# Two-layer transformer: differential attention, gated recurrence, spatial gating and routed experts

A Trainium2 kernel in raw Bass, and a series of changes to it. Each change is traced through the code, then its result is given.

Each engine runs its own instruction stream, and hand-counted semaphores are the only order between them. After a set-up that loads constants and computes the conditioning rows, every stream loops over two layers: projection units on PE, a level-by-level bidirectional scan, attention, an output projection with layer norm, and a routed expert stage. SP streams weights into slots, Act evacuates PSUM and issues loads and stores, GPSIMD does scatters and gathers, and Vector does most elementwise work. Sixteen experts each take 128 rows, and up to nine overflow blocks run only where `nov > j`, with Else branches that keep the semaphore counts equal. The combine gathers expert rows from exp_dram through posi, and the next layer starts when x_ready rises.

## The inputs

The reference program's inputs, by name, type and shape:

~~~text
x_prompt: float32 [1, 128, 1024]
x_sample: float32 [1, 512, 1024]
c: float32 [1, 1024]
cache_k: float32 [1, 2, 128, 4, 2, 64]
cache_v: float32 [1, 2, 128, 4, 128]
state_hgrn: float32 [1, 2, 2, 4, 64, 64]
c_ctx: float32 [1024]
w_ada: float32 [2, 1024, 6144]
b_ada: float32 [2, 6144]
w_in: float32 [2, 1024, 3584]
w_out: float32 [2, 1024, 1024]
diff_lambda: float32 [2, 4, 64]
attn_norm_g: float32 [2, 128]
mlp_ln_g: float32 [2, 256]
mlp_ln_b: float32 [2, 256]
w_spatial: float32 [2, 4, 128, 128]
b_spatial: float32 [2, 4, 128]
hgrn_lb: float32 [2, 2, 256]
hgrn_norm_g: float32 [2, 256]
ln_g: float32 [2, 2, 1024]
ln_b: float32 [2, 2, 1024]
w_router: float32 [1024, 16]
router_bias: float32 [16]
w_gate: float32 [2, 16, 1024, 512]
w_up: float32 [2, 16, 1024, 512]
w_down: float32 [2, 16, 512, 1024]
~~~

## The kernel

This version passes the check below. Parts that the changes do not touch are left out, as marked.

~~~python
import math
from contextlib import ExitStack
import concourse.bass as bass
from concourse import mybir
from concourse.alu_op_type import AluOpType as ALU
ACT = mybir.ActivationFunctionType
AXX = mybir.AxisListType.X
F32 = mybir.dt.float32
I32 = mybir.dt.int32
U8 = mybir.dt.uint8
P = 128
D = 1024
DEPTH = 2
NT = 5
T = NT * P
KD = D // P
NIN = 3584
HA = 4
DQ = 64
SCALE = DQ ** -0.5
HC = 4
LEVELS = [64, 32, 16, 8, 4, 2, 1]
NL = len(LEVELS)
GB = 4
NE = 16
DFF = 512
OVB = 9
NB = NE + OVB
NEG = 1e30
ALPHA = (2 * DEPTH) ** 0.25
EPS = 1e-5
W = 512
SLOT = KD * W
COLS = {"F": 2304, "Q": 2816, "I": 2048, "G": 3328, "UV": 1536, "VA": 1024, "KA": 512, "QA": 0}
N_PJ, N_PJA, N_PJV, N_TR = 45, 25, 20, 30
C_ID, C_TRI, C_W4, C_W16, C_E128, C_J, C_TOK, C_COS, C_SIN, C_SCAN, C_END = (
    0, 128, 384, 388, 404, 420, 429, 434, 690, 946, 1591)
def nth(l, per, n):
    return l * per + n
def loadsA(l, j, uses):
    return l * (192 if j == 2 else 176) + (128 + 16 * uses + (16 if j == 2 else 0))
def lam_init(l):
    return 0.8 - 0.6 * math.exp(-0.3 * l)
def build_program(nc, A):
    with ExitStack() as ctx:
        def sb(name, shape, dt=F32):
            return ctx.enter_context(nc.sbuf_tensor("sb_" + name, shape, dt))
        def sem(name):
            return ctx.enter_context(nc.semaphore(name))
        def dram(name, shape):
            return nc.dram_tensor(name, shape, F32, kind="Internal").ap()
# ... lines 52 to 67 left out
        psum = ctx.enter_context(nc.psum_tensor("psum", [P, 4096], F32))
        ident = cst[:, C_ID:C_ID + P]
        ar = arena
        def view(off, n, pattern=None, **kw):
            v = ar[:, off:off + n]
            return v.rearrange(pattern, **kw) if pattern else v
        HG = 5120
# ... lines 75 to 77 left out
        BW = NT * (P + 1)
# ... lines 79 to 86 left out
        AT = view(HG + 12825, 2560, "p (r h t) -> p r h t", r=2, h=2)
        AT2 = view(HG + 12825, 2560)
        S = view(HG + 15385, 1792, "p (r s e) -> p r s e", r=2, s=7)
# ... lines 90 to 119 left out
        def slotA(j):
            return wA[:, j * SLOT:(j + 1) * SLOT]
        def slotB(j):
            return ar[:, wB + j * SLOT:wB + (j + 1) * SLOT]
        def bank(i, n=512):
            return psum[:, i * 512:i * 512 + n]
# ... lines 126 to 129 left out
        def sm(n):
            o[0] += n
            return small[:, o[0] - n:o[0]]
# ... lines 133 to 153 left out
        novi = ismall[:, 36:37]
        bexi = ismall[:, 40:40 + OVB]
        R = [view(25884 + 80 * i, 80, "p (t e) -> p t e", t=NT) for i in range(12)]
        R9 = view(25884 + 960, OVB * NE, "p (j e) -> p j e", j=OVB)
        R9s = view(25884 + 960 + 144, OVB)
        lamb = view(12288, DEPTH * 4 * 64, "p (l f d) -> p l f d", l=DEPTH, f=4)
        maskf = view(14336, (2 * NL + 1) * P, "p (m t) -> p m t", m=2 * NL + 1)
        lamp = view(13312, DEPTH * 2 * 64, "p (l f d) -> p l f d", l=DEPTH, f=2)
        x_in, consts, lam_in = sem("x_in"), sem("consts"), sem("lam_in")
        bias_in = sem("bias_in")
        cond_ready, ada_mm, ada_free = sem("cond_ready"), sem("ada_mm"), sem("ada_free")
        ada_ready, mod_out = sem("ada_ready"), sem("mod_out")
        zero_ready, zero_out = sem("zero_ready"), sem("zero_out")
# ... lines 167 to 198 left out
        y_stored = [sem("y_stored0"), sem("y_stored1")]
        ov_w, ov_g, ov_pe, ov_act, ov_dve, ov_st = (
            sem("ov_w"), sem("ov_g"), sem("ov_pe"), sem("ov_act"), sem("ov_dve"), sem("ov_st"))
        cmb_in = [sem("cmb_in0"), sem("cmb_in1")]
        cmb_used = sem("cmb_used")
        out_k, out_v, out_s, out_y = sem("out_k"), sem("out_v"), sem("out_s"), sem("out_y")
        passed = {e.engine: sem("passed_" + nm) for nm, e in (
            ("sp", nc.sync), ("pe", nc.tensor), ("act", nc.scalar), ("gp", nc.gpsimd), ("dve", nc.vector))}
        PRE = 2
        def until(eng, signal, n):
            eng.wait_ge(signal, n)
            eng.sem_inc(passed[eng.engine], 1)
        def in_block(l, c0, w=W):
            return bass.AP(A["w_in"].tensor, l * (D * NIN) + c0, [[NIN, P], [P * NIN, KD], [1, w]])
        def out_block(l, c0):
            return bass.AP(A["w_out"].tensor, l * (D * D) + c0, [[D, P], [P * D, KD], [1, W]])
        def gate_up(name, l, e):
            return bass.AP(A[name].tensor, (l * NE + e) * (D * DFF), [[DFF, P], [P * DFF, KD], [1, DFF]])
        def down(l, e):
            return bass.AP(A["w_down"].tensor, (l * NE + e) * (D * DFF), [[D, P], [P * D, 4], [1, D]])
        def rows(name, off, n):
            return bass.AP(A[name].tensor, off, [[0, P], [1, n]])
        def mod_rows(l, m, n):
            return bass.AP(mod_dram.tensor, l * (12 * D) + m * D, [[0, P], [6 * D, 2], [1, n * D]])
        def s3(v, k=KD):
            return v.rearrange("p (k c) -> p k c", k=k)
        block = ctx.enter_context(nc.Block())
        @block.sync
        def _(sp):
            sp.dma_start(condT[:], A["condT"]).then_inc(bias_in, 16)
            sp.dma_start(mrow, bass.AP(A["b_ada"].tensor, 0, [[0, 2], [1, DEPTH * 6 * D]])).then_inc(bias_in, 16)
            with sp.Fori(0, DEPTH) as la:
                with sp.Fori(0, 4) as i:
                    for j in range(3):
                        until(sp, ada_mm, la * 12 + i * 3 + j + 1)
                        src = bass.AP(A["w_ada"].tensor, la * (6 * D * D) + (i * (3 * W) + j * W),
                                      [[6 * D, P], [P * 6 * D, KD], [1, W]])
                        sp.dma_start(s3(slotA(j)), src).then_inc(landedA[j], 16)
            with sp.Fori(0, DEPTH) as l:
                order = ["F", "Q", "I", "UV", "VA", "KA", "QA"]
                until(sp, slots_free, l + 1)
                for b, nm in enumerate(order):
                    if b >= 3:
                        until(sp, pj_done, nth(l, N_PJ, 5 * (b - 2)))
                    dst = s3(slotA(b % 3))
                    if nm == "I":
                        sp.dma_start(dst[:, :, 0:256], in_block(l, COLS["I"], 256)).then_inc(landedA[2], 16)
                        sp.dma_start(dst[:, :, 256:512], in_block(l, COLS["G"], 256)).then_inc(landedA[2], 16)
                    else:
                        sp.dma_start(dst, in_block(l, COLS[nm])).then_inc(landedA[b % 3], 16)
                for half in range(2):
                    b = 7 + half
                    until(sp, pj_done, nth(l, N_PJ, 5 * (b - 2)))
                    sp.dma_start(s3(slotA(b % 3)), out_block(l, half * W)).then_inc(landedA[b % 3], 16)
                until(sp, pj_done, nth(l, N_PJ, N_PJ))
                with sp.Fori(0, NE // 2) as i:
                    for p in range(2):
                        slot, landed = ((slotA, landedA), (slotB, landedB))[p]
                        until(sp, gate_done, nth(l, NE, i * 2 + p + PRE - 1))
                        sp.dma_start(s3(slot(0)), gate_up("w_gate", l, i * 2 + p)).then_inc(landed[0], 16)
                        until(sp, up_done, nth(l, NE, i * 2 + p + PRE - 1))
                        sp.dma_start(s3(slot(1)), gate_up("w_up", l, i * 2 + p)).then_inc(landed[1], 16)
                        until(sp, y_done, nth(l, 2 * NE, i * 4 + 2 * p + 2))
                        sp.dma_start(s3(slot(2), 4), down(l, i * 2 + p)).then_inc(landed[2], 16)
                until(sp, y_done, nth(l, 2 * NE, 2 * NE + 2 * PRE))
                until(sp, pos_ready, l + 1)
                nov = sp.value_load(novi[0:1, :], min_val=0, max_val=OVB)
                with sp.Fori(0, OVB) as j:
                    with sp.If(nov > j):
                        until(sp, ov_pe, l * (6 * OVB) + j * 6 + 1)
                        ex = sp.value_load(bexi[0:1, bass.ds(j, 1)], min_val=0, max_val=NE - 1)
                        sp.dma_start(s3(slotA(0)), gate_up("w_gate", l, ex)).then_inc(ov_w, 16)
                        sp.dma_start(s3(slotA(1)), gate_up("w_up", l, ex)).then_inc(ov_w, 16)
                        sp.dma_start(s3(slotA(2), 4), down(l, ex)).then_inc(ov_w, 16)
                        until(sp, ov_w, l * (48 * OVB) + j * 48 + 48)
                    with sp.Else():
                        sp.sem_inc(ov_w, 48)
            until(sp, x_ready, DEPTH + 1)
            sp.dma_start(A["y"].rearrange("(t p) d -> p t d", p=P), x[:]).then_inc(out_y, 16)
            until(sp, out_y, 16)
            until(sp, out_k, 16 * DEPTH)
            until(sp, out_v, 16 * DEPTH)
            until(sp, out_s, 128 * DEPTH)
        @block.tensor
        def _(pe):
            pe.sem_inc(ada_mm, 3)
            pe.wait_ge(cond_ready, 1)
            pe.wait_ge(consts, 16 * 5)
            with pe.Fori(0, 4 * DEPTH) as i:
                for j in range(3):
# ... lines 289 to 301 left out
            with pe.Fori(0, DEPTH) as l:
                pe.wait_ge(x_ready, l + 1)
                def tile_transposes(n, chunks):
                    for half in range(2):
                        if n > 0:
                            pe.wait_ge(tr_evac, nth(l, N_TR, 2 * n - 1 + half))
                        for q in range(4):
                            mm = pe.transpose(bank(6 + half)[:, q * P:(q + 1) * P], chunks[4 * half + q], ident)
                        mm.then_inc(tr_done, 1)
# ... lines 311 to 314 left out
                def bank_free(n):
                    if 3 <= n < N_PJA + 3:
                        pe.wait_ge(pjA, nth(l, N_PJA, n - 2))
                    elif n >= N_PJA + 3:
                        pe.wait_ge(pjV, nth(l, N_PJV, n - 2 - N_PJA))
                def landed(b):
                    pe.wait_ge(landedA[b % 3], loadsA(l, b % 3, b // 3 + 1))
                def features_unit(b, c):
                    w, n = s3(slotA(b % 3)), 5 * b + c
                    bank_free(n)
                    for cc_ in ([c] if c < 4 else range(4)):
                        out, tok = ((bank(n % 3), slice(P, T)) if c < 4
                                    else (bank(n % 3)[:, cc_ * P:(cc_ + 1) * P], slice(0, P)))
                        for k in range(KD):
                            mm = pe.matmul(out, w[:, k, cc_ * P:(cc_ + 1) * P], hT[:, k, tok],
                                           start=k == 0, stop=k == KD - 1)
                    mm.then_inc(pj_done, 1)
                def tokens_unit(b, t):
                    w, n = s3(slotA(b % 3)), 5 * b + t
                    bank_free(n)
                    for k in range(KD):
                        mm = pe.matmul(bank(n % 3), hT[:, k, t * P:(t + 1) * P], w[:, k, :],
                                       start=k == 0, stop=k == KD - 1)
                    mm.then_inc(pj_done, 1)
# ... lines 339 to 342 left out
                def U(h):
                    return psum[:, (3 + 2 * h) * 512:(3 + 2 * h) * 512 + T]
# ... lines 345 to 408 left out
                def rope_transposes(u):
                    bk = bank(7 if u % 2 else 6)
                    pe.wait_ge(r_ready, nth(l, 10, u + 1))
                    if u >= 2:
                        pe.wait_ge(r_evac, nth(l, 10, u - 1))
                    for q in range(4):
                        mm = pe.transpose(bk[:, q * P:(q + 1) * P], nat[:, u % 2, q * P:(q + 1) * P], ident)
                    mm.then_inc(r_tr, 1)
# ... lines 417 to 423 left out
                def region(n):
                    return psum[:, (n % 2) * 1536:(n % 2) * 1536 + 1280]
                def keys(t):
                    return (640, 768, [5]) if t == 0 else (0, 640, list(range(5)))
# ... lines 428 to 486 left out
                for t in range(NT):
                    pe.wait_ge(h_ready, nth(l, 2 * NT, NT + t + 1))
                    tile_transposes(2 * NT + t, [hh[:, t % 2, k * P:(k + 1) * P] for k in range(KD)])
                    pe.wait_ge(tr_evac, nth(l, N_TR, 4 * NT + 2 * t + 2))
                    for k in range(KD):
                        mm = pe.matmul(bank(3)[:, t * NE:(t + 1) * NE], hTt[:, k, :], rw[:, k, :],
# ... lines 493 to 495 left out
                M = R[0]
# ... lines 497 to 507 left out
                def gather_transposed(p, src, s0, s1):
                    for half in range(2):
                        for q in range(4):
                            k = 4 * half + q
                            mm = pe.transpose(bank(6 + half)[:, q * P:(q + 1) * P], src[:, k * P:(k + 1) * P], ident)
                        mm.then_inc(s0 if half == 0 else s1, 1)
# ... lines 514 to 555 left out
                with pe.Fori(0, OVB) as j:
                    with pe.If(nov > j):
                        pe.wait_ge(ov_g, l * (16 * OVB) + j * 16 + 16)
                        for half in range(2):
                            for q in range(4):
# ... lines 561 to 576 left out
                            for k in range(4):
                                mm = pe.matmul(bank(4 + half), aT[0][:, k, :],
                                               s3(slotA(2), 4)[:, k, half * W:(half + 1) * W],
                                               start=k == 0, stop=k == 3)
                            mm.then_inc(ov_pe, 1)
                    with pe.Else():
                        pe.drain()
                        pe.sem_inc(ov_pe, 6)
                pe.drain()
                pe.sem_inc(slots_free, 1)
        @block.scalar
        def _(act):
            act.dma_start(cst[:], A["cst"]).then_inc(consts, 16)
            act.dma_start(maskf, A["masks"]).then_inc(consts, 16)
            act.dma_start(rw[:], A["w_router"].rearrange("(k p) e -> p k e", p=P)).then_inc(consts, 16)
            act.dma_start(rbias[:], rows("router_bias", 0, NE)).then_inc(consts, 16)
            act.dma_start(lbt, A["lbT"]).then_inc(consts, 16)
            act.dma_start(lamb, bass.AP(A["diff_lambda"].tensor, 0, [[0, P], [1, DEPTH * 256]])
                          .rearrange("p (l f d) -> p l f d", l=DEPTH, f=4)).then_inc(lam_in, 16)
            act.dma_start(x[:], A["x"].rearrange("(t p) d -> p t d", p=P)).then_inc(x_in, 16)
            act.wait_ge(bias_in, 32)
            act.activation(condT[:], condT[:], ACT.Silu).then_inc(cond_ready, 1)
            act.wait_ge(lbs_ready, 1)
            act.activation(lbx, lbx, ACT.Exp)
            act.activation(lams, lams, ACT.Exp).then_inc(lb_exp, 1)
            act.wait_ge(zero_ready, 2)
            act.dma_start(idt_dram.rearrange("(b r) o -> b (r o)", r=P), zrow).then_inc(zero_out, 16)
            act.dma_start(exp_dram[NE * P:, :].rearrange("(b r) d -> r b d", r=P),
                          yb[0].unsqueeze(1).to_broadcast([P, OVB, D])).then_inc(zero_out, 16)
            act.wait_ge(ada_ready, 1)
            act.dma_start(mod_dram.rearrange("l y d -> y l d"),
                          mrow.rearrange("y (l d) -> y l d", l=DEPTH)).then_inc(mod_out, 16)
            act.wait_ge(mod_out, 16)
            act.wait_ge(zero_out, 32)
            with act.Fori(0, DEPTH) as l:
                act.wait_ge(x_ready, l + 1)
                act.dma_start(ishift.rearrange("p y m d -> p y (m d)"), mod_rows(l, 0, 2)).then_inc(m01_in, 16)
                act.dma_start(gate_mod[:], mod_rows(l, 2, 1)).then_inc(m2_in, 16)
                act.dma_start(ag, rows("attn_norm_g", l * 128, 128)).then_inc(prm_in, 16)
                act.dma_start(hg, rows("hgrn_norm_g", l * 256, 256)).then_inc(prm_in, 16)
                act.dma_start(mg, rows("mlp_ln_g", l * 256, 256)).then_inc(prm_in, 16)
                act.dma_start(mb, rows("mlp_ln_b", l * 256, 256)).then_inc(prm_in, 16)
                act.dma_start(wsT.rearrange("p g i -> p (g i)"), bass.AP(A["wsT"].tensor, l * (P * 512), [[512, P], [1, 512]])).then_inc(prm_in, 16)
                act.dma_start(bsT, bass.AP(A["bsT"].tensor, l * (P * 4), [[4, P], [1, 4]])).then_inc(prm_in, 16)
                def tile_evac(n, dst):
                    for half in range(2):
                        act.wait_ge(tr_done, nth(l, N_TR, 2 * n + half + 1))
                        act.activation(dst[:, 4 * half:4 * half + 4, :],
                                       bank(6 + half).rearrange("p (k t) -> p k t", k=4), ACT.Copy).then_inc(tr_evac, 1)
                for t in range(NT):
                    tile_evac(t, hT[:, :, t * P:(t + 1) * P])
                def unit_ready(n):
                    act.wait_ge(pj_done, nth(l, N_PJ, n + 1))
                    return bank(n % 3)
                for b, dst, fn in ((0, kf, ACT.Sigmoid), (1, qf, ACT.Copy)):
                    for c in range(5):
# ... lines 633 to 635 left out
                        else:
                            a = act.activation(dst[:, :, 0:P], pb.rearrange("p (c t) -> p c t", c=4), fn)
                        a.then_inc(pjA, 1)
                plan = [(0, [10, 11, 12, 13, 14]), (2, [15, 16]), (1, [17, 18]), (3, [19])]
                for ci, (c, units) in enumerate(plan):
# ... lines 641 to 648 left out
                    for n in units:
# ... lines 650 to 653 left out
                        else:
                            a = act.activation(uv[:, t, :], pb, ACT.Gelu_apprx_tanh)
                        a.then_inc(pjA, 1)
                    for j in range(NL):
                        act.wait_ge(D_ready, nth(l, 32, 8 * ci + j + 1))
                        act.activation(Eb[:, j % 2], Eb[:, j % 2], ACT.Exp).then_inc(E_ready, 1)
                    act.wait_ge(Q_ready, nth(l, 32, 8 * ci + 6))
                    act.wait_ge(K_ready, nth(l, 32, 8 * ci + 6))
                    beta = bsum[:, c, :, 1:P + 1] if c < 2 else bsum[:, c, :, 0:P]
                    act.activation(Eb[:, 1].rearrange("p (w t) -> p w t", w=NT), beta, ACT.Exp).then_inc(E_ready, 1)
# ... lines 664 to 668 left out
                    if c >= 2:
                        act.wait_ge(s_ready, nth(l, 4, ci + 1))
                        for h in range(2):
                            for dr in range(2):
                                dst = bass.AP(A["new_s"].tensor, l * 32768 + (dr * 16384 + (c - 2 + c - 2 + h) * 4096), [[64, 64], [1, 64]])
                                act.dma_start(dst, S[64 * h:64 * h + 64, dr, (1, 0)[dr], 64 * h:64 * h + 64]).then_inc(out_s, 16)
                act.wait_ge(hg_done, l + 1)
                act.wait_ge(out_s, l * 128 + 128)
                act.dma_start(kT[:, :, 0:P], bass.AP(A["kcT"].tensor, l * 65536, [[512, P], [P, 4], [1, P]])).then_inc(kv_in, 16)
                act.dma_start(vv[:, 0, :], bass.AP(A["cache_v"].tensor, l * 65536, [[512, P], [1, 512]])).then_inc(kv_in, 16)
                for t in range(NT):
                    pb = unit_ready(20 + t)
                    act.activation(vv[:, 5 if t == 0 else t, :], pb, ACT.Copy).then_inc(pjA, 1)
                act.wait_ge(pjA, nth(l, N_PJA, 21))
                act.dma_start(bass.AP(A["new_v"].tensor, l * 65536, [[512, P], [1, 512]]), vv[:, 5, :]).then_inc(out_v, 16)
                for u in range(10):
                    if u == 0:
                        act.wait_ge(r_ready, nth(l, 10, 1))
                        act.dma_start(bass.AP(A["new_k"].tensor, l * 65536, [[512, P], [1, 512]]), nat[:, 0, :]).then_inc(out_k, 16)
                    act.wait_ge(r_tr, nth(l, 10, u + 1))
                    t = u % 5
# ... lines 690 to 695 left out
                def exps(n):
                    nk = P if n < 4 else T
                    act.wait_ge(nm_ready, nth(l, 20, n + 1))
                    for m in range(2):
                        a = act.activation(Pb[:, n % 2, m, 0:nk], psum[:, (n % 2) * 1536 + m * 640:(n % 2) * 1536 + m * 640 + nk],
                                           ACT.Exp, bias=negm[:, 2 * n + m:2 * n + m + 1], scale=SCALE,
                                           accum_out=Z[:, 2 * n + m:2 * n + m + 1])
                    a.then_inc(p_ready, 1)
                exps(0)
                for n in range(20):
# ... lines 706 to 709 left out
                    if n >= 2:
                        act.wait_ge(pv_done, nth(l, 20, n - 1))
                    act.activation(pdT[:, n % 2, 0:nk], psum[:, (n % 2) * 1536:(n % 2) * 1536 + nk], ACT.Copy).then_inc(at_evac, 1)
                act.wait_ge(mix_ready, l + 1)
                act.dma_start(lnb[:, 0, :], rows("ln_g", l * 2048, D)).then_inc(ln1_in, 16)
                act.dma_start(lnb[:, 1, :], rows("ln_b", l * 2048, D)).then_inc(ln1_in, 16)
                act.dma_start(shift2.rearrange("p y m d -> p y (m d)"), mod_rows(l, 3, 2)).then_inc(m34_in, 16)
                for t in range(NT):
                    tile_evac(NT + t, hT[:, :, t * P:(t + 1) * P])
                act.wait_ge(pjV, nth(l, N_PJV, N_PJV))
                act.dma_start(gate_mod[:], mod_rows(l, 5, 1)).then_inc(m5_in, 16)
                for t in range(NT):
                    act.wait_ge(h_ready, nth(l, 2 * NT, NT + t + 1))
# ... lines 723 to 731 left out
                with act.Fori(0, NE // 2) as i:
# ... lines 733 to 741 left out
                    act.wait_ge(yA_evac, nth(l, NE, i * 2 + 2))
                    act.dma_start(bass.AP(exp_dram.tensor, i * (2 * P * D), [[D, P], [1, D]]), yb[0]).then_inc(y_stored[0], 16)
                    for half in range(2):
                        act.wait_ge(y_done, nth(l, 2 * NE, i * 4 + 3 + half + 2 * PRE))
                        if half == 0:
                            act.wait_ge(y_stored[1], l * 128 + i * 16 + 16)
                        act.activation(yb[1][:, half * W:(half + 1) * W], bank(4 + half), ACT.Copy).then_inc(yB_evac, 1)
                    act.wait_ge(yB_evac, nth(l, NE, i * 2 + 2 + 2))
                    act.dma_start(bass.AP(exp_dram.tensor, i * (2 * P * D) + P * D, [[D, P], [1, D]]), yb[1]).then_inc(y_stored[1], 16)
                until(act, y_stored[0], l * 128 + 144)
                until(act, pos_ready, l + 1)
                nov = act.value_load(novi[0:1, :], min_val=0, max_val=OVB)
                with act.Fori(0, OVB) as j:
                    with act.If(nov > j):
# ... lines 756 to 761 left out
                        act.wait_ge(ov_pe, l * (6 * OVB) + j * 6 + 7)
                        act.activation(yb[0], psum[:, 2048:3072], ACT.Copy).then_inc(ov_act, 1)
                        act.wait_ge(ov_act, l * (4 * OVB) + j * 4 + 4)
                        act.dma_start(bass.AP(exp_dram.tensor, j * (P * D) + NE * P * D, [[D, P], [1, D]]), yb[0]).then_inc(ov_st, 16)
                        until(act, ov_st, l * (16 * OVB) + j * 16 + 16)
                    with act.Else():
                        act.drain()
                        act.sem_inc(ov_act, 4)
                        act.sem_inc(ov_st, 16)
        @block.gpsimd
        def _(gp):
            gp.memset(mhalf, -0.5)
            gp.memset(zrow, 0.0).then_inc(zero_ready, 1)
            gp.memset(yb[0], 0.0).then_inc(zero_ready, 1)
            with gp.Fori(0, DEPTH) as l:
                until(gp, x_ready, l + 1)
                def inv_sqrt(n, dst, src):
                    until(gp, var_ready, nth(l, 5, n))
                    gp.tensor_scalar(dst, src, EPS, None, ALU.add)
                    gp.drain()
                    gp.tensor_tensor(dst, dst, mhalf[:, 0:dst.shape[1]], ALU.pow).then_inc(rstd_ready, 1)
                order = [0, 2, 1, 3]
                for ci, c in enumerate(order):
                    if ci % 2 == 0:
                        if ci:
                            until(gp, o_mm, nth(l, 4, 2))
                        else:
                            until(gp, tr_done, nth(l, N_TR, 10))
                        gp.memset(AT2, 0.0).then_inc(at_zero, 1)
                    until(gp, k_ready, nth(l, 4, ci + 1))
                    for j in range(1, NL + 1):
                        until(gp, E_ready, nth(l, 40, 10 * ci + j))
                        if ci or j > 1:
                            until(gp, lv_mm, nth(l, 64, 16 * ci + 2 * j - 2))
                        gp.tensor_tensor(Kb[:, j % 2], kf[:, c], Eb[:, (j - 1) % 2], ALU.mult).then_inc(K_ready, 1)
                    until(gp, E_ready, nth(l, 40, 10 * ci + (9 if c < 2 else 8)))
                    until(gp, K_ready, nth(l, 32, 8 * ci + 7))
                    gp.tensor_tensor(kf[:, c], kf[:, c], Eb[:, 0 if c < 2 else 1], ALU.mult).then_inc(K_ready, 1)
                inv_sqrt(1, rstd, mv[:, :, 1])
                inv_sqrt(2, rs, ms)
# ... lines 802 to 804 left out
                for t in range(NT):
                    for q in range(2):
                        gp.indirect_dma_start(idt_dram, bass.IndirectOffsetOnAxis(ap=posi[:, t, q:q + 1], axis=0),
                                              cst[:, C_TOK + t:C_TOK + t + 1], None).then_inc(id_scat, 16)
                until(gp, id_scat, l * 160 + 160)
                until(gp, h_stored[0], l * 48 + 48)
# ... lines 811 to 822 left out
                with gp.Fori(0, OVB) as j:
                    with gp.If(nov > j):
                        until(gp, ov_pe, l * (6 * OVB) + j * 6 + 1)
                        gp.tensor_copy(ismall[:, 62:63], ismall[:, bass.ds(j + (10 + NE), 1)])
                        gp.drain()
                        gp.indirect_dma_start(xg[0], None, tok_dram,
                                              bass.IndirectOffsetOnAxis(ap=ismall[:, 62:63], axis=0)).then_inc(ov_g, 16)
                    with gp.Else():
                        gp.dma_start(spare[0:1, bass.ds(j, 1)], idt_dram[0:1, :]).then_inc(ov_g, 16)
                    until(gp, ov_g, l * (16 * OVB) + j * 16 + 16)
                until(gp, y_stored[0], l * 128 + 144)
                until(gp, y_stored[1], l * 128 + 144)
                until(gp, ov_st, l * (16 * OVB) + 16 * OVB)
                for t in range(NT):
                    if t >= 2:
                        until(gp, cmb_used, nth(l, NT, t - 1))
                    for q, dst in enumerate((xg[t % 2], yb[t % 2])):
                        gp.indirect_dma_start(dst, None, exp_dram,
                                              bass.IndirectOffsetOnAxis(ap=posi[:, t, q:q + 1], axis=0)).then_inc(cmb_in[t % 2], 16)
                inv_sqrt(5, rstd, mv[:, :, 1])
        @block.vector
        def _(v):
            dr_ = v.drain
            def tt(out, a, b, op=ALU.mult):
                return v.tensor_tensor(out, a, b, op)
            def ts(out, a, s1, s2=None, op0=ALU.mult, op1=ALU.add):
                return v.tensor_scalar(out, a, s1, s2, op0) if s2 is None else v.tensor_scalar(out, a, s1, s2, op0, op1)
            def stt(out, a, s, b, op0, op1):
                return v.scalar_tensor_tensor(out, a, s, b, op0, op1)
            v.wait_ge(consts, 80)
            v.wait_ge(lam_in, 16)
            v.tensor_copy(masks[:], maskf)
            v.tensor_copy(lbm, lbt[:, 0, :])
            for l_ in range(1, DEPTH):
                dr_()
                tt(lbm, lbm, lbt[:, l_, :], ALU.max)
            dr_()
            tt(lbx, lbt, lbm.unsqueeze(1).to_broadcast([P, DEPTH, 4]), ALU.subtract)
# ... lines 861 to 898 left out
            with v.Fori(0, DEPTH) as l:
# ... lines 900 to 907 left out
                def modulated(dst, t, m):
                    y = 0 if t == 0 else 1
                    stt(dst, m[:, y, 1, :], 1.0, x[:, t, :], ALU.add, ALU.mult)
                    dr_()
                    return tt(dst, dst, m[:, y, 0, :], ALU.add)
                v.wait_ge(m01_in, l * 16 + 16)
                for t in range(NT):
                    if t >= 2:
                        v.wait_ge(tr_done, nth(l, N_TR, 2 * (t - 1)))
                    modulated(hin[:, t % 2, :], t, ishift).then_inc(h_ready, 1)
                dr_()
                v.wait_ge(tr_done, nth(l, N_TR, 10))
                v.memset(gpad[:, :, 0:1], 0.0)
                v.wait_ge(prm_in, nth(l, 96, 96))
                ts(ag, ag, oml_l)
                order = [0, 2, 1, 3]
                def w5(ap):
                    return ap.rearrange("p (w t) -> p w t", w=NT)
                def distance(c, j, dst):
                    m = LEVELS[j]
                    nb = P // (2 * m)
                    b0 = 1 if c < 2 else 0
                    beta = bsum[:, c, :, b0:b0 + P].rearrange("p w (b u m) -> p w b u m", b=nb, u=2)
                    out = dst.rearrange("p (w b u m) -> p w b u m", w=NT, b=nb, u=2)
                    mid = bsum[:, c, :, 1:P + 1].rearrange("p w (b u m) -> p w b u m", b=nb, u=2)[:, :, :, 0, m - 1:m]
                    midb = mid.to_broadcast([P, NT, nb, m])
                    tt(out[:, :, :, 1, :], beta[:, :, :, 1, :], midb, ALU.subtract)
                    return tt(out[:, :, :, 0, :], midb, beta[:, :, :, 0, :], ALU.subtract)
                for ci, c in enumerate(order):
                    pair, dr = c % 2, c // 2
                    if ci == 0:
                        until(v, pjA, nth(l, N_PJA, 5))
                    if ci % 2 == 0:
                        if ci:
                            until(v, o_mm, nth(l, 4, 2))
                            until(v, out_s, l * 128 + 64)
                        dr_()
                        v.memset(S2, 0.0)
                        dr_()
                        v.sem_inc(s_zero, 1)
                    dr_()
                    ts(gpad[:, :, 1:P + 1], w5(kf[:, c]), omlb[:, c:c + 1], lb[:, c:c + 1]).then_inc(f_ready, 1)
# ... lines 950 to 953 left out
                    dr_()
                    if ci:
                        v.wait_ge(K_ready, nth(l, 32, 8 * ci))
                    distance(c, 0, Eb[:, 0]).then_inc(D_ready, 1)
                    distance(c, 1, Eb[:, 1]).then_inc(D_ready, 1)
                    if ci % 2 == 0:
                        until(v, at_zero, nth(l, 2, ci // 2 + 1))
                    def take(j):
                        mk = masks[:, 0 if j == 0 else dr * NL + j, :].unsqueeze(1).to_broadcast([P, NT, P])
                        for h in range(2):
                            dr_()
                            until(v, lv_mm, nth(l, 64, 16 * ci + 2 * j + h + 1))
                            v.copy_predicated(w5(AT[:, dr, h, :]), mk,
                                              w5(psum[:, (3 + 2 * h) * 512:(3 + 2 * h) * 512 + T])).then_inc(lv_acc, 1)
                    if ci == 0:
                        v.wait_ge(pjA, nth(l, N_PJA, 10))
                    for j in range(1, NL + 1):
                        v.wait_ge(E_ready, nth(l, 40, 10 * ci + j))
                        if ci or j > 1:
                            v.wait_ge(lv_mm, nth(l, 64, 16 * ci + 2 * j - 2))
                        tt(Qb[:, j % 2], qf[:, c], Eb[:, (j - 1) % 2]).then_inc(Q_ready, 1)
                        take(j - 1)
                        if j + 1 < NL:
                            dr_()
                            v.wait_ge(K_ready, nth(l, 32, 8 * ci + j))
                            distance(c, j + 1, Eb[:, (j + 1) % 2]).then_inc(D_ready, 1)
                    take(NL)
                    dr_()
                    v.wait_ge(K_ready, nth(l, 32, 8 * ci + 7))
                    b0 = 1 if c < 2 else 0
                    tt(w5(Eb[:, 0]), bsum[:, c, :, P:P + 1].to_broadcast([P, NT, P]), bsum[:, c, :, b0:b0 + P],
# ... lines 985 to 998 left out
                    if dr == 1:
                        for h in range(2):
                            v.wait_ge(o_mm, nth(l, 4, 2 * pair + h + 1))
                            c0 = (3 + 2 * h) * 512
                            v.tensor_copy(oc[:, :, (2 * pair + h) * 64:(2 * pair + h) * 64 + 64],
                                          w5(psum[:, c0:c0 + T])[:, :, 64 * h:64 * h + 64]).then_inc(o_evac, 1)
                v.wait_ge(pjA, nth(l, N_PJA, 20))
                vv_ = uv[:, :, 256:512]
                for t in range(NT):
# ... lines 1008 to 1018 left out
                dr_()
                tt(vv_, vv_, mb.unsqueeze(1).to_broadcast([P, NT, 256]), ALU.add).then_inc(v_ready, 1)
                sq = view(HG + 8345, 1280, "p (t c) -> p t c", t=NT)
                sq4 = view(HG + 8345, 1280, "p (t h e) -> p (t h) e", t=NT, h=HC)
# ... lines 1023 to 1043 left out
                v.sem_inc(hg_done, 1)
                v.wait_ge(out_s, l * 128 + 128)
                for u in range(10):
                    t = u % 5
# ... lines 1048 to 1050 left out
                    if u == 2:
                        v.wait_ge(out_k, l * 16 + 16)
                    v.wait_ge(pj_done, nth(l, N_PJ, n + 1))
                    pb = bank(n % 3)
                    dst = nat[:, u % 2, :]
# ... lines 1056 to 1073 left out
                def maxima(n):
                    nk = P if n < 4 else T
                    v.wait_ge(sc_done, nth(l, 20, n + 1))
                    c0 = (n % 2) * 1536
                    v.tensor_reduce(nmx, psum[:, c0:c0 + 1280].rearrange("p (m k) -> p m k", m=2)[:, :, 0:nk], AXX, ALU.max)
                    dr_()
                    ts(negm[:, 2 * n:2 * n + 2], nmx, -SCALE).then_inc(nm_ready, 1)
                    dr_()
                dr_()
                maxima(0)
                for n in range(20):
# ... lines 1085 to 1093 left out
                        v.wait_ge(at_tr, nth(l, 20, n - 1))
                    stt(pd[:, n % 2, 0:nk], Pb[:, n % 2, 1, 0:nk], cc[:, n:n + 1], Pb[:, n % 2, 0, 0:nk],
                        ALU.mult, ALU.add).then_inc(pd_ready, 1)
                    t = n // 4 - 1
                    if n % 4 == 1 and t >= 0 or n == 19:
                        for t in ([t] if n < 19 else [4]):
                            until(v, pv_done, nth(l, 20, 4 * t + 4))
                            rz0 = rZ[:, 8 * t:8 * t + 8].rearrange("p (h m) -> p h m", h=HA)[:, :, 0:1]
                            dr_()
                            tt(oa[:, t, :].rearrange("p (h e) -> p h e", h=HA),
                               bank(6 + t % 2).rearrange("p (h e) -> p h e", h=HA),
                               rz0.to_broadcast([P, HA, P])).then_inc(oa_evac, 1)
                dr_()
                sqa = view(HG + 13824, 2560, "p (t c) -> p t c", t=NT)
# ... lines 1108 to 1117 left out
                dr_()
                tt(oa4, oa4, ag.unsqueeze(1).to_broadcast([P, 20, P])).then_inc(mix_ready, 1)
                def layer_norm(n, landed, each):
                    dr_()
# ... lines 1122 to 1129 left out
                        dr_()
                        tt(x[:, t, :], x[:, t, :], lnb[:, 0, :])
                        dr_()
                        tt(x[:, t, :], x[:, t, :], lnb[:, 1, :], ALU.add)
                        dr_()
                        each(t)
                until(v, m2_in, l * 16 + 16)
                for t in range(NT):
                    y = 0 if t == 0 else 1
                    for half in range(2):
                        n = 35 + 2 * t + half
                        cs = slice(half * W, (half + 1) * W)
                        dr_()
                        v.wait_ge(pj_done, nth(l, N_PJ, n + 1))
                        tt(x1t[half], bank(n % 3), gate_mod[:, y, cs]).then_inc(pjV, 1)
                        dr_()
                        stt(x[:, t, cs], x[:, t, cs], ALPHA, x1t[half], ALU.mult, ALU.add)
                        dr_()
                        v.bn_stats(stats[:, t, half, :], x[:, t, cs])
                until(v, m34_in, l * 16 + 16)
                def moe_input(t):
                    if t >= 2:
                        v.wait_ge(tr_done, nth(l, N_TR, 4 * NT + 2 * (t - 1)))
                        v.wait_ge(h_stored[t % 2], (l * 48 if t % 2 == 0 else l * 32) + 16 * (t // 2))
                    modulated(hh[:, t % 2, :], t, shift2).then_inc(h_ready, 1)
                layer_norm(4, ln1_in, moe_input)
# ... lines 1156 to 1159 left out
                def over(v1, n=NE):
                    return v1.unsqueeze(1).to_broadcast([P, NT, n])
                def each_of(vt, n=NE):
                    return vt.to_broadcast([P, NT, n])
# ... lines 1164 to 1167 left out
                def col(i):
                    return s4[:, :, i]
                def f(i):
                    return g4[i].rearrange("p t g -> p (t g)")
# ... lines 1172 to 1264 left out
                with v.Fori(0, NE // 2) as i:
# ... lines 1266 to 1272 left out
                    for half in range(2):
                        v.wait_ge(y_done, nth(l, 2 * NE, i * 4 + 1 + half + 2 * PRE))
                        if half == 0:
                            v.wait_ge(y_stored[0], l * 128 + i * 16 + 16)
                        v.tensor_copy(yb[0][:, half * W:(half + 1) * W], bank(4 + half)).then_inc(yA_evac, 1)
                dr_()
                nov = v.value_load(novi[0:1, :], min_val=0, max_val=OVB)
                with v.Fori(0, OVB) as j:
                    with v.If(nov > j):
                        v.wait_ge(ov_pe, l * (6 * OVB) + j * 6 + 4)
                        v.wait_ge(ov_act, l * (4 * OVB) + j * 4 + 2)
                        tt(av[0], sg[0], bank(1)).then_inc(ov_dve, 1)
                    with v.Else():
                        v.drain()
                        v.sem_inc(ov_dve, 1)
                until(v, m5_in, l * 16 + 16)
                for t in range(NT):
                    y = 0 if t == 0 else 1
                    a, b = xg[t % 2], yb[t % 2]
                    dr_()
                    v.wait_ge(cmb_in[t % 2], (l * 96 if t % 2 == 0 else l * 64) + 32 * (t // 2 + 1))
                    ts(a, a, wt[:, t, 0:1])
                    dr_()
                    stt(a, b, wt[:, t, 1:2], a, ALU.mult, ALU.add)
                    dr_()
                    tt(a, a, gate_mod[:, y, :])
                    dr_()
# ... lines 1300 to 1305 left out
def shape_constants(np):
# ... lines 1307 to 1322 left out
        sin[:, o:o + 16], sin[:, o + 16:o + 32] = -np.sin(ang), np.sin(ang)
    c[:, C_COS:C_COS + 256] = cos.reshape(4, P, 64).transpose(1, 0, 2).reshape(P, 256)
    c[:, C_SIN:C_SIN + 256] = sin.reshape(4, P, 64).transpose(1, 0, 2).reshape(P, 256)
    scan = np.ones((NT, P + 1), np.float32)
    scan[:, 0] = 0
    c[:, C_SCAN:C_END] = scan.reshape(1, -1)
    m = np.zeros((P, 2 * NL + 1, P), np.float32)
    s, t = np.arange(P)[:, None], np.arange(P)[None]
    m[:, 0] = s == t
    for j, h in enumerate(LEVELS):
        same = s // (2 * h) == t // (2 * h)
        su, tu = (s // h) % 2, (t // h) % 2
        m[:, 1 + j] = same & (su == 0) & (tu == 1)
        m[:, 1 + NL + j] = same & (su == 1) & (tu == 0)
    return c, m
def kernel(**inputs):
# ... lines 1339 to 1363 left out
    A = {}
    for name in arrays:
        arrays[name] = np.ascontiguousarray(arrays[name])
        A[name] = nc.dram_tensor(name, list(arrays[name].shape), mb.dt.from_np(arrays[name].dtype), kind="ExternalInput").ap()
    for name, shape in outs.items():
        A[name] = nc.dram_tensor(name, list(shape), mb.dt.float32, kind="ExternalOutput").ap()
# ... lines 1370 to 1376 left out
~~~

## The check

Each version is built for the chip and then run in the instruction-level simulator with its race detector on. The run must end, and the outputs must be finite and agree with the reference within bounds. A version can fail by a data race (a PSUM bank conflict among them), a semaphore race, a deadlock, NaN or inf, wrong values, a read of memory that it has not written, or a refusal by the build. The simulator fills memory that was never written with NaN and refuses most reads of bytes that still belong to an earlier tile.

## Change 1, to the kernel above

~~~diff
--- before.py
+++ after.py
@@ -157,7 +157,6 @@
         R9 = view(25884 + 960, OVB * NE, "p (j e) -> p j e", j=OVB)
         R9s = view(25884 + 960 + 144, OVB)
         lamb = view(12288, DEPTH * 4 * 64, "p (l f d) -> p l f d", l=DEPTH, f=4)
-        maskf = view(14336, (2 * NL + 1) * P, "p (m t) -> p m t", m=2 * NL + 1)
         lamp = view(13312, DEPTH * 2 * 64, "p (l f d) -> p l f d", l=DEPTH, f=2)
         x_in, consts, lam_in = sem("x_in"), sem("consts"), sem("lam_in")
         bias_in = sem("bias_in")
@@ -587,7 +586,7 @@
         @block.scalar
         def _(act):
             act.dma_start(cst[:], A["cst"]).then_inc(consts, 16)
-            act.dma_start(maskf, A["masks"]).then_inc(consts, 16)
+            act.dma_start(masks[:], A["masks"]).then_inc(consts, 16)
             act.dma_start(rw[:], A["w_router"].rearrange("(k p) e -> p k e", p=P)).then_inc(consts, 16)
             act.dma_start(rbias[:], rows("router_bias", 0, NE)).then_inc(consts, 16)
             act.dma_start(lbt, A["lbT"]).then_inc(consts, 16)
@@ -851,7 +850,6 @@
                 return v.scalar_tensor_tensor(out, a, s, b, op0, op1)
             v.wait_ge(consts, 80)
             v.wait_ge(lam_in, 16)
-            v.tensor_copy(masks[:], maskf)
             v.tensor_copy(lbm, lbt[:, 0, :])
             for l_ in range(1, DEPTH):
                 dr_()
@@ -957,7 +955,7 @@
                     distance(c, 0, Eb[:, 0]).then_inc(D_ready, 1)
                     distance(c, 1, Eb[:, 1]).then_inc(D_ready, 1)
                     if ci % 2 == 0:
-                        until(v, at_zero, nth(l, 2, ci // 2 + 1))
+                        v.wait_ge(at_zero, nth(l, 2, ci // 2 + 1))
                     def take(j):
                         mk = masks[:, 0 if j == 0 else dr * NL + j, :].unsqueeze(1).to_broadcast([P, NT, P])
                         for h in range(2):
@@ -1133,7 +1131,7 @@
                         tt(x[:, t, :], x[:, t, :], lnb[:, 1, :], ALU.add)
                         dr_()
                         each(t)
-                until(v, m2_in, l * 16 + 16)
+                v.wait_ge(m2_in, l * 16 + 16)
                 for t in range(NT):
                     y = 0 if t == 0 else 1
                     for half in range(2):
@@ -1146,7 +1144,7 @@
                         stt(x[:, t, cs], x[:, t, cs], ALPHA, x1t[half], ALU.mult, ALU.add)
                         dr_()
                         v.bn_stats(stats[:, t, half, :], x[:, t, cs])
-                until(v, m34_in, l * 16 + 16)
+                v.wait_ge(m34_in, l * 16 + 16)
                 def moe_input(t):
                     if t >= 2:
                         v.wait_ge(tr_done, nth(l, N_TR, 4 * NT + 2 * (t - 1)))
@@ -1285,7 +1283,7 @@
                     with v.Else():
                         v.drain()
                         v.sem_inc(ov_dve, 1)
-                until(v, m5_in, l * 16 + 16)
+                v.wait_ge(m5_in, l * 16 + 16)
                 for t in range(NT):
                     y = 0 if t == 0 else 1
                     a, b = xg[t % 2], yb[t % 2]
@@ -1326,7 +1324,7 @@
     scan = np.ones((NT, P + 1), np.float32)
     scan[:, 0] = 0
     c[:, C_SCAN:C_END] = scan.reshape(1, -1)
-    m = np.zeros((P, 2 * NL + 1, P), np.float32)
+    m = np.zeros((P, 2 * NL + 1, P), np.uint8)
     s, t = np.arange(P)[:, None], np.arange(P)[None]
     m[:, 0] = s == t
     for j, h in enumerate(LEVELS):
~~~

The change builds the masks as uint8 on the host, loads them by DMA straight into masks without maskf, and makes four Vector until calls plain waits. Two things are to be checked: whether A["masks"] reaches masks in the element type and layout that copy_predicated reads, and whether consts at 80 still covers that load before take uses it.

`shape_constants` now allocates `m` as np.uint8, and each comparison stores 0 or 1 in one of 15 planes. `A[name]` takes its type from `arrays[name].dtype`, so the DRAM tensor holds bytes. The declaration of `masks` is among the lines left out; `U8`, which is defined at the top and used in no other printed line, is taken to be its type. The Trainium skill's page "DMA: Bandwidth & Descriptors" ties a cast during DMA to transfers issued from GpSimd. Act issues this one, but both sides are bytes, so nothing is cast. Each partition receives 15 × 128 = 1920 bytes, and take indexes `masks` by partition, plane and column, the index order of `m`.

Act's five constant loads add 16 each to consts, so 80 needs all five complete, the mask load included. `v.wait_ge(consts, 80)` stands before Vector's layer loop, hence before every take. `maskf` had one reader, the deleted copy, so nothing else loses its source.

The waits on at_zero, m2_in, m34_in and m5_in keep their thresholds. The dropped increments went to passed, on which no printed line waits.

Verdict: it passes the check.

Result: the version passed the check.

## Change 2, to the kernel above

~~~diff
--- before.py
+++ after.py
@@ -915,8 +915,8 @@
                     if t >= 2:
                         v.wait_ge(tr_done, nth(l, N_TR, 2 * (t - 1)))
                     modulated(hin[:, t % 2, :], t, ishift).then_inc(h_ready, 1)
-                dr_()
                 v.wait_ge(tr_done, nth(l, N_TR, 10))
+                dr_()
                 v.memset(gpad[:, :, 0:1], 0.0)
                 v.wait_ge(prm_in, nth(l, 96, 96))
                 ts(ag, ag, oml_l)
@@ -936,11 +936,11 @@
                 for ci, c in enumerate(order):
                     pair, dr = c % 2, c // 2
                     if ci == 0:
-                        until(v, pjA, nth(l, N_PJA, 5))
+                        v.wait_ge(pjA, nth(l, N_PJA, 5))
                     if ci % 2 == 0:
                         if ci:
-                            until(v, o_mm, nth(l, 4, 2))
-                            until(v, out_s, l * 128 + 64)
+                            v.wait_ge(o_mm, nth(l, 4, 2))
+                            v.wait_ge(out_s, l * 128 + 64)
                         dr_()
                         v.memset(S2, 0.0)
                         dr_()
@@ -957,7 +957,7 @@
                     distance(c, 0, Eb[:, 0]).then_inc(D_ready, 1)
                     distance(c, 1, Eb[:, 1]).then_inc(D_ready, 1)
                     if ci % 2 == 0:
-                        until(v, at_zero, nth(l, 2, ci // 2 + 1))
+                        v.wait_ge(at_zero, nth(l, 2, ci // 2 + 1))
                     def take(j):
                         mk = masks[:, 0 if j == 0 else dr * NL + j, :].unsqueeze(1).to_broadcast([P, NT, P])
                         for h in range(2):
~~~

The change puts the drain before the gpad memset after the tr_done wait, and replaces four Vector until calls in the scan set-up with wait_ge. Two things are to be checked: whether the memset of gpad starts only after the earlier Vector writes and the transposes reading hin have finished, and whether S2 is cleared only after the o_mm and out_s waits hold.

Vector's five `modulated(hin[:, t % 2, :], t, ishift)` calls each raise h_ready, and PE's tile_transposes raises tr_done twice per tile. The threshold `nth(l, N_TR, 10)` is 30l + 10, reached when both halves of all five tiles have been transposed. The new order is the wait, `dr_()`, then `v.memset(gpad[:, :, 0:1], 0.0)`. No Vector engine instruction was moved between them. The memset therefore starts with the transposes complete and the Vector pipe empty.

At ci = 2 Vector waits for o_mm at 4l + 2 and out_s at 128l + 64, then drains, then clears S2. Act's stores for c = 2 are 2 heads × 2 directions, four DMAs of 16, which is the 64. The stores for c = 3 cannot fill that count: before them Act waits on D_ready for ci = 2, which Vector raises only after the clear. So 64 means that all four stores have landed.

The pjA and at_zero thresholds are unchanged, and no printed line waits on passed.

Verdict: it passes the check.

Result: the version passed the check.

## Change 3, on top of change 1

~~~diff
--- before.py
+++ after.py
@@ -598,15 +598,13 @@
             act.wait_ge(lbs_ready, 1)
             act.activation(lbx, lbx, ACT.Exp)
             act.activation(lams, lams, ACT.Exp).then_inc(lb_exp, 1)
-            act.wait_ge(zero_ready, 2)
+            act.wait_ge(zero_ready, 1)
             act.dma_start(idt_dram.rearrange("(b r) o -> b (r o)", r=P), zrow).then_inc(zero_out, 16)
-            act.dma_start(exp_dram[NE * P:, :].rearrange("(b r) d -> r b d", r=P),
-                          yb[0].unsqueeze(1).to_broadcast([P, OVB, D])).then_inc(zero_out, 16)
             act.wait_ge(ada_ready, 1)
             act.dma_start(mod_dram.rearrange("l y d -> y l d"),
                           mrow.rearrange("y (l d) -> y l d", l=DEPTH)).then_inc(mod_out, 16)
             act.wait_ge(mod_out, 16)
-            act.wait_ge(zero_out, 32)
+            act.wait_ge(zero_out, 16)
             with act.Fori(0, DEPTH) as l:
                 act.wait_ge(x_ready, l + 1)
                 act.dma_start(ishift.rearrange("p y m d -> p y (m d)"), mod_rows(l, 0, 2)).then_inc(m01_in, 16)
@@ -771,7 +769,6 @@
         def _(gp):
             gp.memset(mhalf, -0.5)
             gp.memset(zrow, 0.0).then_inc(zero_ready, 1)
-            gp.memset(yb[0], 0.0).then_inc(zero_ready, 1)
             with gp.Fori(0, DEPTH) as l:
                 until(gp, x_ready, l + 1)
                 def inv_sqrt(n, dst, src):
@@ -934,11 +931,11 @@
                 for ci, c in enumerate(order):
                     pair, dr = c % 2, c // 2
                     if ci == 0:
-                        until(v, pjA, nth(l, N_PJA, 5))
+                        v.wait_ge(pjA, nth(l, N_PJA, 5))
                     if ci % 2 == 0:
                         if ci:
-                            until(v, o_mm, nth(l, 4, 2))
-                            until(v, out_s, l * 128 + 64)
+                            v.wait_ge(o_mm, nth(l, 4, 2))
+                            v.wait_ge(out_s, l * 128 + 64)
                         dr_()
                         v.memset(S2, 0.0)
                         dr_()
@@ -960,7 +957,7 @@
                         mk = masks[:, 0 if j == 0 else dr * NL + j, :].unsqueeze(1).to_broadcast([P, NT, P])
                         for h in range(2):
                             dr_()
-                            until(v, lv_mm, nth(l, 64, 16 * ci + 2 * j + h + 1))
+                            v.wait_ge(lv_mm, nth(l, 64, 16 * ci + 2 * j + h + 1))
                             v.copy_predicated(w5(AT[:, dr, h, :]), mk,
                                               w5(psum[:, (3 + 2 * h) * 512:(3 + 2 * h) * 512 + T])).then_inc(lv_acc, 1)
                     if ci == 0:
@@ -1095,7 +1092,7 @@
                     t = n // 4 - 1
                     if n % 4 == 1 and t >= 0 or n == 19:
                         for t in ([t] if n < 19 else [4]):
-                            until(v, pv_done, nth(l, 20, 4 * t + 4))
+                            v.wait_ge(pv_done, nth(l, 20, 4 * t + 4))
                             rz0 = rZ[:, 8 * t:8 * t + 8].rearrange("p (h m) -> p h m", h=HA)[:, :, 0:1]
                             dr_()
                             tt(oa[:, t, :].rearrange("p (h e) -> p h e", h=HA),
@@ -1137,8 +1134,8 @@
                     for half in range(2):
                         n = 35 + 2 * t + half
                         cs = slice(half * W, (half + 1) * W)
+                        v.wait_ge(pj_done, nth(l, N_PJ, n + 1))
                         dr_()
-                        v.wait_ge(pj_done, nth(l, N_PJ, n + 1))
                         tt(x1t[half], bank(n % 3), gate_mod[:, y, cs]).then_inc(pjV, 1)
                         dr_()
                         stt(x[:, t, cs], x[:, t, cs], ALPHA, x1t[half], ALU.mult, ALU.add)
~~~

The change drops the zero fill of exp_dram's overflow rows and the yb[0] memset behind it, lowers the zero_ready and zero_out thresholds, and simplifies several Vector waits. Two things are to be checked: whether every exp_dram row that the combine gathers through posi has been written by an expert store, and whether zero_ready at 1 means zrow is filled before its DMA reads it.

Act's expert loop stores yb[0] at row 256i and yb[1] at row 256i + 128, 128 rows each, so eight trips write all 2048 rows below NE * P. Overflow block j is stored under `act.If(nov > j)`. Every engine skips a block with j >= nov, so a posi inside one would name a row that no expert computes. Two picks for each of 640 tokens are 1280 rows, and however they are split over the experts, at most nine blocks are needed beyond the experts' own, so no pick has to be dropped. Correct routing, whose lines are left out, then keeps posi below NE * P + nov * P, where every row is stored. GPSIMD gathers only after both y_stored waits and ov_st at 144l + 144. Vector fills both 512-column halves of yb[0] before its expert store.

zero_ready now has one increment, attached to `gp.memset(zrow, 0.0)`, so count 1 means that this memset has completed. One DMA then reads zrow and raises zero_out to 16, the new threshold.

The Vector waits keep their thresholds, and nothing printed waits on passed. The pj_done wait and the drain both still precede the multiply into `x1t[half]`.

Verdict: it passes the check.

Result: the version passed the check.

## Change 4, on top of change 3

~~~diff
--- before.py
+++ after.py
@@ -579,7 +579,6 @@
                                                start=k == 0, stop=k == 3)
                             mm.then_inc(ov_pe, 1)
                     with pe.Else():
-                        pe.drain()
                         pe.sem_inc(ov_pe, 6)
                 pe.drain()
                 pe.sem_inc(slots_free, 1)
@@ -762,7 +761,6 @@
                         act.dma_start(bass.AP(exp_dram.tensor, j * (P * D) + NE * P * D, [[D, P], [1, D]]), yb[0]).then_inc(ov_st, 16)
                         until(act, ov_st, l * (16 * OVB) + j * 16 + 16)
                     with act.Else():
-                        act.drain()
                         act.sem_inc(ov_act, 4)
                         act.sem_inc(ov_st, 16)
         @block.gpsimd
@@ -910,8 +908,8 @@
                     if t >= 2:
                         v.wait_ge(tr_done, nth(l, N_TR, 2 * (t - 1)))
                     modulated(hin[:, t % 2, :], t, ishift).then_inc(h_ready, 1)
-                dr_()
                 v.wait_ge(tr_done, nth(l, N_TR, 10))
+                dr_()
                 v.memset(gpad[:, :, 0:1], 0.0)
                 v.wait_ge(prm_in, nth(l, 96, 96))
                 ts(ag, ag, oml_l)
@@ -956,8 +954,8 @@
                     def take(j):
                         mk = masks[:, 0 if j == 0 else dr * NL + j, :].unsqueeze(1).to_broadcast([P, NT, P])
                         for h in range(2):
+                            v.wait_ge(lv_mm, nth(l, 64, 16 * ci + 2 * j + h + 1))
                             dr_()
-                            v.wait_ge(lv_mm, nth(l, 64, 16 * ci + 2 * j + h + 1))
                             v.copy_predicated(w5(AT[:, dr, h, :]), mk,
                                               w5(psum[:, (3 + 2 * h) * 512:(3 + 2 * h) * 512 + T])).then_inc(lv_acc, 1)
                     if ci == 0:
@@ -969,8 +967,8 @@
                         tt(Qb[:, j % 2], qf[:, c], Eb[:, (j - 1) % 2]).then_inc(Q_ready, 1)
                         take(j - 1)
                         if j + 1 < NL:
+                            v.wait_ge(K_ready, nth(l, 32, 8 * ci + j))
                             dr_()
-                            v.wait_ge(K_ready, nth(l, 32, 8 * ci + j))
                             distance(c, j + 1, Eb[:, (j + 1) % 2]).then_inc(D_ready, 1)
                     take(NL)
                     dr_()
@@ -1278,14 +1276,13 @@
                         v.wait_ge(ov_act, l * (4 * OVB) + j * 4 + 2)
                         tt(av[0], sg[0], bank(1)).then_inc(ov_dve, 1)
                     with v.Else():
-                        v.drain()
                         v.sem_inc(ov_dve, 1)
                 v.wait_ge(m5_in, l * 16 + 16)
                 for t in range(NT):
                     y = 0 if t == 0 else 1
                     a, b = xg[t % 2], yb[t % 2]
-                    dr_()
                     v.wait_ge(cmb_in[t % 2], (l * 96 if t % 2 == 0 else l * 64) + 32 * (t // 2 + 1))
+                    dr_()
                     ts(a, a, wt[:, t, 0:1])
                     dr_()
                     stt(a, b, wt[:, t, 1:2], a, ALU.mult, ALU.add)
~~~

The change removes the drains before sem_inc in three overflow Else branches and moves several Vector drains after the waits they preceded. Two things are to be checked: whether ov_pe, ov_act and ov_dve reach each awaited count only after the engine work it stands for, and whether in take the earlier writes of AT have landed before copy_predicated runs.

In layer 0 each trip of Vector's overflow loop adds one to ov_dve, so block j's product is count j + 1. The If adds it through `tt(av[0], sg[0], bank(1)).then_inc(ov_dve, 1)`, at completion. The Else now holds only `v.sem_inc(ov_dve, 1)`, run by the sequencer. The Trainium skill's page "PSUM — Partial Sum Buffer" states that the sequencer waits for earlier instructions to be dispatched, not completed. Take nov = 2: Vector enters j = 2 without a wait, and that sem_inc can lift the count from 1 to 2 while block 1's product still runs. Whatever waits for 2 before it reads av[0] (that wait is among the lines left out) can then pass on an unfinished product.

PE's Else has the same fault: its 6 can release Act's wait for `j * 6 + 7` before the last down matmul ends. It comes later, since the product belongs at `j * 6 + 4`. Act's Else is ordered by Act's own waits on ov_act and ov_st.

In take, `dr_()` still stands between earlier AT writes and `v.copy_predicated`, so that place holds.

Verdict: it fails with a semaphore race.

Result: the version failed with a semaphore race.

~~~text
SemaphoreRace: PE (I-2698) waits for semaphore $205 ov_dve >= 2, which can be met by DVE (I-6033) (incremented it to 2) and also by DVE (I-6035) (incremented it to 3): on hardware the wait may pass after either.
~~~

## Change 5, on top of change 3

~~~diff
--- before.py
+++ after.py
@@ -201,12 +201,10 @@
         cmb_in = [sem("cmb_in0"), sem("cmb_in1")]
         cmb_used = sem("cmb_used")
         out_k, out_v, out_s, out_y = sem("out_k"), sem("out_v"), sem("out_s"), sem("out_y")
-        passed = {e.engine: sem("passed_" + nm) for nm, e in (
-            ("sp", nc.sync), ("pe", nc.tensor), ("act", nc.scalar), ("gp", nc.gpsimd), ("dve", nc.vector))}
         PRE = 2
         def until(eng, signal, n):
             eng.wait_ge(signal, n)
-            eng.sem_inc(passed[eng.engine], 1)
+            eng.wait_ge(consts, 80)
         def in_block(l, c0, w=W):
             return bass.AP(A["w_in"].tensor, l * (D * NIN) + c0, [[NIN, P], [P * NIN, KD], [1, w]])
         def out_block(l, c0):
@@ -1134,8 +1132,8 @@
                     for half in range(2):
                         n = 35 + 2 * t + half
                         cs = slice(half * W, (half + 1) * W)
+                        dr_()
                         v.wait_ge(pj_done, nth(l, N_PJ, n + 1))
-                        dr_()
                         tt(x1t[half], bank(n % 3), gate_mod[:, y, cs]).then_inc(pjV, 1)
                         dr_()
                         stt(x[:, t, cs], x[:, t, cs], ALPHA, x1t[half], ALU.mult, ALU.add)
~~~

The change removes the passed semaphores, makes until follow its wait with a second wait on consts, and swaps a drain with the pj_done wait. Two things are to be checked: whether consts reaches 80 without depending on any engine held in until, and whether each semaphore stays ordered between its waits and later increments without the increments of passed.

Act's stream opens with five loads, each `.then_inc(consts, 16)`, and its first wait, `act.wait_ge(bias_in, 32)`, comes after all the set-up loads are issued. Five times 16 is 80, and these transfers need nothing from SP, GPSIMD or Vector. No printed line lowers consts. The second wait inside until is therefore met once the loads land and stays met, so it can hold no engine in a circle.

until still performs `eng.wait_ge(signal, n)` with its old threshold, and no printed line waits on passed. In the overflow loops SP still stops at ov_w `j * 48 + 48` before a later Else can add 48. GPSIMD still stops at ov_g `j * 16 + 16` in every trip, and Act at ov_st `j * 16 + 16` in its If. PE, Act and Vector still drain before the sem_inc in their Else branches, so no later increment overtakes engine work.

The swapped `dr_()` and pj_done wait both precede the multiply into `x1t[half]`, with no engine instruction between them.

Verdict: it passes the check.

Result: the version passed the check.

## Change 6, on top of change 3

~~~diff
--- before.py
+++ after.py
@@ -787,8 +787,7 @@
                     until(gp, k_ready, nth(l, 4, ci + 1))
                     for j in range(1, NL + 1):
                         until(gp, E_ready, nth(l, 40, 10 * ci + j))
-                        if ci or j > 1:
-                            until(gp, lv_mm, nth(l, 64, 16 * ci + 2 * j - 2))
+                        until(gp, lv_mm, nth(l, 64, 16 * ci + 2 * j - 2)) if ci or j > 1 else None
                         gp.tensor_tensor(Kb[:, j % 2], kf[:, c], Eb[:, (j - 1) % 2], ALU.mult).then_inc(K_ready, 1)
                     until(gp, E_ready, nth(l, 40, 10 * ci + (9 if c < 2 else 8)))
                     until(gp, K_ready, nth(l, 32, 8 * ci + 7))
@@ -825,7 +824,7 @@
                                               bass.IndirectOffsetOnAxis(ap=ismall[:, 62:63], axis=0)).then_inc(ov_g, 16)
                     with gp.Else():
                         gp.dma_start(spare[0:1, bass.ds(j, 1)], idt_dram[0:1, :]).then_inc(ov_g, 16)
-                    until(gp, ov_g, l * (16 * OVB) + j * 16 + 16)
+                until(gp, ov_g, l * (16 * OVB) + 16 * OVB)
                 until(gp, y_stored[0], l * 128 + 144)
                 until(gp, y_stored[1], l * 128 + 144)
                 until(gp, ov_st, l * (16 * OVB) + 16 * OVB)
@@ -910,8 +909,8 @@
                     if t >= 2:
                         v.wait_ge(tr_done, nth(l, N_TR, 2 * (t - 1)))
                     modulated(hin[:, t % 2, :], t, ishift).then_inc(h_ready, 1)
-                dr_()
                 v.wait_ge(tr_done, nth(l, N_TR, 10))
+                dr_()
                 v.memset(gpad[:, :, 0:1], 0.0)
                 v.wait_ge(prm_in, nth(l, 96, 96))
                 ts(ag, ag, oml_l)
@@ -1134,8 +1133,8 @@
                     for half in range(2):
                         n = 35 + 2 * t + half
                         cs = slice(half * W, (half + 1) * W)
+                        dr_()
                         v.wait_ge(pj_done, nth(l, N_PJ, n + 1))
-                        dr_()
                         tt(x1t[half], bank(n % 3), gate_mod[:, y, cs]).then_inc(pjV, 1)
                         dr_()
                         stt(x[:, t, cs], x[:, t, cs], ALPHA, x1t[half], ALU.mult, ALU.add)
~~~

The change moves GPSIMD's ov_g wait from each overflow iteration to after the loop, rewrites one if as a conditional expression, and reorders two Vector drains. Two things are to be checked: whether each PE wait on ov_g still means that iteration's gather into xg[0] has fully landed, and whether ismall[:, 62:63] is rewritten only after the preceding gather has read it.

PE's block j waits for ov_g at `l * (16 * OVB) + j * 16 + 16`. Each GPSIMD trip adds 16 by a DMA: the If gathers into xg[0], the Else copies one element into spare. With the in-loop until gone, the Else has no wait. Take layer 0 and nov = 2: block 1's gather should bring the count to 32. GPSIMD then issues the seven Else copies for j = 2 to 8 while that gather is in flight, 7 × 16 = 112 further increments. The Trainium skill's page "DMA: Bandwidth & Descriptors" says that DMAs in flight on one semaphore can fill each other's count. PE's wait for 32 can be met by the copies with xg[0] still partly unwritten, which is a semaphore race.

ismall[:, 62:63] is rewritten only in an If, behind ov_pe at `j * 6 + 1`. PE reaches that after finishing the preceding active block, whose ov_g wait precedes any Else copy, so that gather has completed. The conditional expression issues the same waits, and both moved drains still precede their writes.

Verdict: it fails with a semaphore race.

Result: the version failed with a semaphore race.

~~~text
SemaphoreRace: PE (I-2649) waits for semaphore $202 ov_g >= 32, which can be met by Pool (I-4163) (incremented it to 32) and also by Pool (I-4171) (incremented it to 144): on hardware the wait may pass after either.
~~~
